# A change to a kernel

A Trainium2 kernel in raw Bass. Each change is traced through the code before it is run; then its result is given, and at the end why.

## The inputs

From the reference program:

~~~python
D_MODEL = 2048
BATCH = 1
SEQ = 256
DEPTH = 1
CHUNK = 64
Q_BLOCK = 128
SB_HEADS = 8
SB_HEAD_DIM = 128
D_SB = SB_HEADS * SB_HEAD_DIM
D_CONV = D_MODEL // 2
CONV_WIDTH = 31
D_FF = 4 * D_MODEL
EPS = 1e-6
IN_SPLITS = (D_SB, D_SB, D_SB, D_CONV, D_CONV, D_MODEL, D_MODEL)
D_IN = sum(IN_SPLITS)
MEM_LEN = 256
RMS_EPS = 1e-6
DN_HEAD_DIM = 128
DN_WIDTH = D_MODEL // 2
DN_HEADS = DN_WIDTH // DN_HEAD_DIM
DN_CONV = 4
DN_CHUNK = 64
RW_HEAD_DIM = 64
RW_WIDTH = D_MODEL - DN_WIDTH
RW_HEADS = RW_WIDTH // RW_HEAD_DIM
RW_DECAY_LORA = 64
RW_AAA_LORA = 64
RW_GATE_LORA = 128
RW_GN_EPS = 64e-5
DN_COLS = 4 * DN_WIDTH + 2 * DN_HEADS
RW_COLS = 3 * RW_WIDTH + RW_DECAY_LORA + RW_AAA_LORA + RW_GATE_LORA
IN_COLS = DN_COLS + RW_COLS
XA_HEADS = 4
XA_HEAD_DIM = 128
XA_WIDTH = XA_HEADS * XA_HEAD_DIM
FFN_HIDDEN = 4 * D_MODEL
_drawn_inputs = setup_inputs
def setup_inputs(seed=0):
    out = dict(first_inputs(seed))
    for name, value in second_inputs(seed + 1).items():
        if name != "x":
            out[name + "_2"] = value
    return out
def setup_inputs(seed=0):
    import zlib
    import numpy as np
    out = dict(_drawn_inputs(seed))
    spreads = {}
    factors = {'g_conv_ln': 3.865,
     'b_conv_ln': 4.654,
     'g_post_mix': 3.362,
     'g_pre_mlp': 3.772,
     'g_post_mlp': 4.06,
     'mix_norm_w_2': 4.854,
     'dn_norm_w_2': 64.0,
     'rw_w2_2': 64.0,
     'rw_a0_2': 5.393,
     'rw_a2_2': 5.964,
     'rw_k_k_2': 64.0,
     'rw_k_a_2': 8.0,
     'rw_ln_w_2': 175.908,
     'rw_ln_b_2': 200.0,
     'xa_norm_w_2': 42.911,
     'mem_norm_w_2': 43.053,
     'ffn_norm_w_2': 35.328,
     'final_norm_w_2': 21.082}
    for name, (base, spread) in spreads.items():
        noise = np.random.default_rng([zlib.crc32(name.encode()), seed]).standard_normal(out[name].shape)
        drawn = base * np.exp(spread * noise) if base else spread * noise
        out[name] = jnp.asarray(drawn.astype(out[name].dtype))
    for name, factor in factors.items():
        out[name] = (out[name] * factor).astype(out[name].dtype)
    return out
~~~

## The kernel

This version passes the check below. Parts that the changes do not touch are left out, as marked.

~~~python
from contextlib import ExitStack
import numpy as np
import concourse.bass as bass
from concourse import mybir
F32 = mybir.dt.float32
F32R = mybir.dt.float32r
ALU = mybir.AluOpType
ACT = mybir.ActivationFunctionType
AX = mybir.AxisListType
P = 128
T = 256
D = 2048
DT = D // P
EPS = 1e-6
PAD = 4
COLS = T + PAD
BW = 256
KG = 4
RING = 4
# ... lines 20 to 41 left out
DN_H, RW_H, RW_D = 8, 16, 64
RW_DECAY = float(np.exp(-0.5))
# ... lines 44 to 47 left out
    before = (i[:, None] < i[None, :]).astype(np.float32)
# ... lines 49 to 62 left out
class Gemm:
    def __init__(self, plan, name, w, k, n0, n, x, kind, dst, x_from=0, bias=None, k0=0, apart=P, norm=None):
        self.name, self.w, self.n0, self.x, self.kind, self.dst = name, w, n0, x, kind, dst
        self.k0, self.x_from, self.bias, self.apart, self.norm = k0, x_from, bias, apart, norm
        self.groups = k // (P * KG)
        self.blocks = n // BW
        self.b0, self.s0, self.sum0, self.sq0 = plan.blocks, plan.slabs, plan.sums, plan.squares
        self.unroll = 4 if self.groups == 1 else 2
        self.turn = self.unroll * self.groups
        plan.blocks += self.blocks
        plan.slabs += self.blocks * self.groups
        plan.sums += self.blocks if kind != "store" else 0
        plan.squares += self.blocks if kind == "relu2" else 0
        plan.stages.append(self)
        assert self.s0 % RING == 0 and self.turn % RING == 0
    def slab(self, i, block, j):
        o = block * self.groups + j
        return o % RING, self.s0 // RING + i * (self.turn // RING) + o // RING, self.s0 + i * self.turn + o
# ... lines 81 to 85 left out
    def done(self, ins, name, r=0):
        self.n += 1
        assert self.at(name, r) == self.n, (name, r, self.names[(self.n - 1) % len(self.names)])
        ins.then_inc(self.sem, 1)
    def wait(self, eng, name, r=0):
        eng.wait_ge(self.sem, self.at(name, r))
# ... lines 92 to 95 left out
def build_program(nc, a, out):
    plan = Plan()
    ctx = ExitStack()
    with ctx:
# ... lines 100 to 107 left out
        def sem(name):
            return ctx.enter_context(nc.semaphore(name))
        raw = at("raw", [P, RING, KG, BW], F32)
        hi = at("hi", [P, RING, KG, BW], F32R)
        lo = at("lo", [P, RING, KG, BW], F32R)
        half = at("half", [P, 2, T], F32)
        sq = at("sq", [P, 2, T], F32)
# ... lines 115 to 118 left out
        xa = at("xa", [P, DT, 2 * T], F32R)
        xb_at = top[0]
        xb = at("xb", [P, DT, 2 * T], F32R)
        work_at = top[0]
        work = at("work", [P, 64, COLS], F32)
# ... lines 124 to 130 left out
        def const(name):
            return cst[:, CONSTS.index(name), :]
        def v1(name, i=0):
            return vec[:, V1[name] + i:V1[name] + i + 1]
        pg = ctx.enter_context(nc.psum_tensor("pg", [P, 2, 2, 2 * T], F32))
        p4 = ctx.enter_context(nc.psum_tensor("p4", [P, 4, 512], F32))
        ps = [p4[:, n] for n in range(4)]
# ... lines 138 to 186 left out
        def act_link(ins):
            seq["act"] += 1
            ins.then_inc(act_seq, 1)
            nc.scalar.wait_ge(act_seq, seq["act"])
        def run_blocks(eng, n, unroll, body, after=None, each=None):
# ... lines 192 to 236 left out
        def split_hi(act, g, i, v, each=None):
# ... lines 238 to 244 left out
        def take_half(act, g, i, v):
# ... lines 246 to 251 left out
            else:
                for t in range(2):
                    c = g.bias + 2 * (i * g.unroll + v) + t
                    ins = nc.scalar.activation(half[:, t], pg[:, par, t, T:2 * T], ACT.Identity,
                                               bias=vec[:, bass.ds(c, 1)])
                ins.then_inc(half_out, 1)
        def gemm_act(act, g, after=None, follows=None, each=None):
            def block(i, v):
                split_hi(act, g, i, v + 1, each)
                take_half(act, g, i, v)
            run_blocks(act, g.blocks - 1, g.unroll, block, after, each)
            if follows:
                split_hi(act, follows, 0, 0, each)
            n = g.blocks - 1
            take_half(act, g, n // g.unroll, n % g.unroll)
            if after:
                after(n)
        def split_lo(dve, g, i, v, each=None):
# ... lines 270 to 321 left out
        def gemm_dve(dve, g, after=None, follows=None, each=None):
            def block(i, v):
                split_lo(dve, g, i, v + 1, each)
                evacuate(dve, g, i, v)
            run_blocks(dve, g.blocks - 1, g.unroll, block, after, each)
            if follows:
                split_lo(dve, follows, 0, 0, each)
            n = g.blocks - 1
            evacuate(dve, g, n // g.unroll, n % g.unroll)
            if after:
                after(n)
        def gemm_pe(pe, g, after=None, x_tiles=None, of=None, each=None):
            def block(i, v, waits=False):
                par = (g.b0 + v) % 2
                pe.wait_ge(evacuated, g.b0 + i * g.unroll + v + 1)
                for j in range(g.groups):
                    slot, turn, s = g.slab(i, v, j)
                    pe.wait_ge(hi_ready, s + 1)
                    if waits and of:
                        pe.wait_ge(evacuated, of.b0 + KG // 2 * (j + 1) + 2)
                    elif waits:
                        pe.wait_ge(x_ready, x_tiles + KG * (j + 1))
                    for t in range(2):
                        c = t * g.apart
                        for k in range(KG):
                            kk = g.x_from + j * KG + k
                            nc.tensor.matmul(pg[:, par, t, :], lhsT=hi[:, slot, k, c:c + P], rhs=g.x[:, kk, :],
                                             start=(j == 0 and k == 0), stop=False)
                    pe.wait_ge(lo_ready, s + 1 + RING)
                    for t in range(2):
                        c = t * g.apart
                        for k in range(KG):
                            kk = g.x_from + j * KG + k
                            ins = nc.tensor.matmul(pg[:, par, t, 0:T], lhsT=lo[:, slot, k, c:c + P],
                                                   rhs=g.x[:, kk, 0:T], start=False,
                                                   stop=(j == g.groups - 1 and k == KG - 1))
                    ins.then_inc(slab_used, 1)
                    if each:
                        each()
            if x_tiles is not None or of:
                for v in range(g.unroll):
                    block(0, v, waits=(v == 0))
                    if after:
                        after(v)
                rest = g.blocks - g.unroll
                run_blocks(pe, rest, g.unroll, lambda i, v: block(i + 1, v),
                           (lambda t: after(t + g.unroll)) if after else None, each)
            else:
                run_blocks(pe, g.blocks, g.unroll, block, after, each)
# ... lines 371 to 443 left out
        def mem_act(act, k):
# ... lines 445 to 447 left out
            nc.scalar.activation(xb[:, k, 0:T], work[:, MEM + k, PAD:COLS], ACT.Copy,
                                 scale=v2("mem_norm_w_2", k)).then_inc(mem_hi, 1)
# ... lines 450 to 461 left out
            nc.tensor.matmul(ps[1][:, 0:T], lhsT=const("ones"), rhs=work[:, MEM_SUM, PAD:COLS], start=True,
                             stop=True).then_inc(mem_sum, 1)
        def norm_pool(pool, n, each=None):
# ... lines 465 to 478 left out
            nc.tensor.matmul(ps[0][:, 0:T], lhsT=const("ones"), rhs=sq_sum[:, :], start=True, stop=True).then_inc(norm_sum, 1)
# ... lines 480 to 523 left out
                ins = nc.tensor.matmul(ps[0][:, 0:T], lhsT=const("ones"), rhs=sq[:, k % 2],
                                       start=(k == 0), stop=(k == DT - 1))
# ... lines 526 to 528 left out
        def norm_split_dve(dve, m, x, src, off, tile0, gain, x_tiles, tmp=half, k0=0, k1=DT):
# ... lines 530 to 599 left out
        def skip(n):
            for _ in range(n):
                yield
# ... lines 603 to 651 left out
                nc.tensor.matmul(ps[1][:, P:T], lhsT=const("ones"), rhs=la[:, T:3 * P], start=False,
                                 stop=True).then_inc(att_s, 1)
        def att_act(act, m):
            h = m // 2
            if m % 2 == 0 and h > 0:
                act.wait_ge(att_o, h)
                nc.scalar.activation(xb[:, h - 1, 0:T], ps[3][:, 0:T], ACT.Copy).then_inc(att_hi, 1)
            if h >= SB_H:
                return
            if m % 2 == 0:
# ... lines 662 to 664 left out
                nc.scalar.activation(vt[:, :, :], ps[2][:, 0:T].rearrange("p (a b) -> p a b", a=2),
                                     ACT.Copy).then_inc(att_vt, 1)
# ... lines 667 to 669 left out
                nc.scalar.activation(la[:, :], la[:, :], ACT.Ln, bias=1.0).then_inc(att_ln, 1)
            else:
                act.wait_ge(att_t, h + 1)
                nc.scalar.activation(la[:, :], zs[:, :], ACT.Exp).then_inc(att_a, 1)
        def att_dve(dve, m):
# ... lines 675 to 681 left out
            if m % 2 == 0:
# ... lines 683 to 685 left out
                nc.vector.tensor_scalar(zs[:, :], ps[0][:, 0:3 * P], SB_D ** -0.5, None, ALU.mult).then_inc(att_zs, 1)
# ... lines 687 to 689 left out
                nc.vector.tensor_tensor(diag(la), diag(la), both("before"), ALU.mult).then_inc(att_sp, 1)
# ... lines 691 to 701 left out
                    ins = nc.tensor.matmul(ps[0][:, 0:T], lhsT=const("ones"), rhs=work[:, TY + c, PAD:COLS],
                                           start=(c == 0), stop=(c == 7))
# ... lines 704 to 707 left out
                    ins = nc.tensor.matmul(ps[1][:, 0:T], lhsT=const("ones"), rhs=work[:, 16 + c, PAD:COLS],
                                           start=(c == 0), stop=(c == 7))
                ins.then_inc(ln_var, 1)
        def ln_act(act, m):
            if m == 0:
                act.wait_ge(ln_mid, 1)
                nc.scalar.activation(ln_tmp, conv_y, ACT.Square).then_inc(ln_sq, 1)
            if m == 2:
                act.wait_ge(ln_var, 1)
                act_link(nc.scalar.activation(rs[:, :], ps[1][:, 0:T], ACT.Ln, scale=1.0 / CV, bias=EPS))
                nc.scalar.activation(rs[:, :], rs[:, :], ACT.Exp, scale=-0.5).then_inc(ln_std, 1)
            if m == 3:
                act.wait_ge(ln_y, 1)
                for c in range(8):
                    ins = nc.scalar.activation(work[:, 16 + c, PAD:COLS], work[:, TY + c, PAD:COLS], ACT.Sigmoid,
                                               scale=v1("g_conv_ln", c), bias=v1("b_conv_ln", c))
                ins.then_inc(ln_sig, 1)
            if m == 5:
                act.wait_ge(ln_f, 1)
                nc.scalar.activation(xb[:, 8:16, 0:T], conv_y, ACT.Copy).then_inc(ln_hi, 1)
# ... lines 728 to 749 left out
        def pair(x, m, a0=0, a1=T):
            return x[:, 2 * m:2 * m + 2, a0:a1]
        def merge_act(act, m):
            if m >= 0:
                act.wait_ge(merged, m + 1)
                nc.scalar.activation(pair(xa, m), pair(gates(TGS), m), ACT.Copy).then_inc(merged_hi, 1)
        def merge_dve(dve, m):
            if m >= 1:
                dve.wait_ge(merged_hi, m)
                nc.vector.tensor_tensor(pair(xa, m - 1, T, 2 * T), pair(gates(TGS), m - 1),
                                        pair(xa, m - 1).bitcast(F32), ALU.subtract).then_inc(x_ready, 2)
# ... lines 761 to 766 left out
        def v2(name, i=0):
            c = NV1 + V2[name] + i
# ... lines 769 to 777 stand in the diff
        g_rv = Gemm(plan, "rw v", w2in, D, 4112 + 2048, 1024, xa, "normed", (work, RV, PAD), norm=4)
        g_oa = Gemm(plan, "w_out dn", a["w_out_2"], D // 2, 0, D, xb, "add", (resid, 0, 0))
# ... lines 780 to 786 left out
        def over(name, shape, region, byte):
            start = {"xa": xa_at, "xb": xb_at, "work": work_at}[region]
# ... lines 789 to 795 stand in the diff
        dn_xt = slot("dn_xt", 3)
        dn_nm, dn_tt = (over(f"dn_{x}", [P, 8, HALF], "xb", 4096 * n) for n, x in ((4, "nm"), (5, "tt")))
# ... lines 798 to 806 left out
        gt, gc, eg, nbeg = small[:, 0:32], small[:, 32:48], small[:, 48:64], small[:, 64:80]
        ea, rw_mid, fac, omka = small[:, 80:81], small[:, 81:97], small[:, 97:105], small[:, 105:113]
        al = small[0:DN_H, 113:115]
        rw_c = over("rw_c", [P, 16, P + 1], "work", 8 * COLS * 4)
        rw_ep = over("rw_ep", [P, 16, P + 1], "work", 0)
# ... lines 812 to 817 stand in the diff
        rw_tt = over("rw_tt", [P, 8, HALF], "work", GA * COLS * 4)
        rw_kk = over("rw_kk", [P, 8, T], "xb", 16384)
        rw_a = over("rw_a", [P, 8, T], "xb", 16384 + 8192)
# ... lines 821 to 930 left out
        class Trio:
            def __init__(self, name, pe, dve, act, pool=None):
                self.pool = Steps(sem(f"{name}_pool"), pool) if pool else None
                self.pe, self.dve, self.act = (Steps(sem(f"{name}_{e}"), x) for e, x in
                                               (("pe", pe), ("dve", dve), ("act", act)))
                self.first = self.dve
# ... lines 937 to 943 stand in the diff
            nc.vector.tensor_tensor(work[:, pair, PAD:COLS], work[:, pair, PAD:COLS],
                                    dnc[:, conv_at(m):conv_at(m) + 2], ALU.mult).then_inc(dn_silu, 1)
        def conv_dve(dve, m):
            dve.wait_ge(evacuated, dn_block(m) + 3)
            for j in range(4):
                for c in (2 * m, 2 * m + 1):
                    acc = dnc[:, conv_at(m) + c % 2]
                    x = work[:, c, PAD - 3 + j:PAD - 3 + j + T]
                    if j == 0:
                        ins = nc.vector.tensor_scalar(acc, x, v2("dn_conv_w_2", c), None, ALU.mult)
                    else:
                        ins = nc.vector.scalar_tensor_tensor(out=acc, in0=x, scalar=v2("dn_conv_w_2", 24 * j + c),
                                                             in1=acc, op0=ALU.mult, op1=ALU.add)
                    if j < 3:
                        seq["dve"] += 1
                        ins.then_inc(dve_seq, 1)
                if j < 3:
                    dve.wait_ge(dve_seq, seq["dve"])
            ins.then_inc(dn_acc, 1)
        def conv_act(act, m):
            act.wait_ge(dn_acc, m + 1)
            pair = slice(2 * m, 2 * m + 2)
            nc.scalar.activation(work[:, pair, PAD:COLS], dnc[:, conv_at(m):conv_at(m) + 2], ACT.Sigmoid).then_inc(dn_sig, 1)
        z_pair = lambda v: work[:, DZ + 2 * v:DZ + 2 * v + 2, PAD:COLS]
        def z_act(act, v):
            act.wait_ge(evacuated, dn_block(12 + v) + 3)
            if v:
                act.wait_ge(z_done, v)
            nc.scalar.activation(shift_d[:, :, :], z_pair(v), ACT.Sigmoid).then_inc(z_sig, 1)
        def z_dve(dve, v):
# ... lines 974 to 1029 stand in the diff
            act.wait_ge(masks_in, 32)
            GT.act.done(nc.scalar.activation(gb, gb, ACT.Sigmoid), "beta")
            GT.dve.wait(act, "dt")
            act_link(nc.scalar.activation(s8, ga, ACT.Abs))
# ... lines 1034 to 1044 stand in the diff
            GT.dve.done(nc.vector.tensor_scalar(ga, ga, al[:, 1:2], None, ALU.add), "dt")
            GT.act.wait(dve, "ln")
            GT.dve.done(nc.vector.scalar_tensor_tensor(out=s8, in0=ga, scalar=0.0, in1=s8, op0=ALU.max, op1=ALU.add), "soft")
# ... lines 1048 to 1067 stand in the diff
                for n, x in enumerate((s8, gb)):
# ... lines 1069 to 1078 stand in the diff
                  ["e", "eq", "v", "k"] + inv_act + ["v0", "s1", "v1"])
        quad = lambda n: p4[:, n:n + 2, :].rearrange("p a (b c) -> p (a b) c", b=4)
# ... lines 1081 to 1083 left out
        def dn_pe(pe, r):
            H = 4 * r
            q2 = lambda base, n: p4[:, base + n // 4, (n % 4) * P:(n % 4 + 1) * P]
# ... lines 1087 to 1093 stand in the diff
            for n, (hh, c) in enumerate(units):
                col = gt[:, 16 + 8 * c + H + hh:16 + 8 * c + H + hh + 1]
# ... lines 1096 to 1106 left out
            for n, (hh, c) in enumerate(units):
                ins = nc.tensor.matmul(q2(0, n), lhsT=chunk(DK + H + hh, c), rhs=chunk(DQ + H + hh, c), start=True, stop=True)
# ... lines 1109 to 1114 stand in the diff
            DN.dve.wait(pe, "attn", r)
            for hh in range(4):
# ... lines 1117 to 1150 left out
        def dn_act(act, r):
            H = 4 * r
# ... lines 1153 to 1159 left out
            for n, (hh, c) in enumerate(units):
                beta = gt[:, 16 + 8 * c + H + hh:16 + 8 * c + H + hh + 1]
# ... lines 1162 to 1177 left out
        def dn_dve(dve, r):
            H = 4 * r
# ... lines 1180 to 1191 left out
            DN.pe.wait(dve, "kk", r)
# ... lines 1193 to 1222 left out
        DF = Trio("dnf", ["sum"], ["o1", "o2", "lo"], ["sq", "ln", "root", "hi"])
# ... lines 1224 to 1229 left out
        def dnf_pe(pe):
            yield
            DF.act.wait(pe, "sq")
            DF.pe.done(eight("ones", dn_sq), "sum")
            yield
        def dnf_act(act):
# ... lines 1236 to 1238 left out
            DF.pe.wait(act, "sum")
            DF.act.done(nc.scalar.activation(dn_rr[:, :, :], all4, ACT.Ln, scale=1.0 / 128, bias=EPS), "ln")
            DF.act.wait(act, "ln")
            DF.act.done(nc.scalar.activation(dn_rr[:, :, :], dn_rr[:, :, :], ACT.Exp, scale=-0.5), "root")
            yield
        def dnf_dve(dve):
            yield from skip(3)
            DF.act.wait(dve, "root")
# ... lines 1247 to 1250 left out
            DF.dve.wait(dve, "o1")
            DF.dve.done(nc.vector.tensor_tensor(dn_o, dn_o, work[:, DZ:DZ + 8, PAD:COLS], ALU.mult), "o2")
            yield
        def dn_hi_act(act):
            DF.dve.wait(act, "o2")
            DF.act.done(nc.scalar.activation(xb[:, 0:8, 0:T], dn_o, ACT.Copy), "hi")
        def dn_lo_dve(dve):
            DF.act.wait(dve, "hi")
            DF.dve.done(nc.vector.tensor_tensor(xb[:, 0:8, T:2 * T], dn_o, xb[:, 0:8, 0:T].bitcast(F32), ALU.subtract), "lo")
# ... lines 1260 to 1265 left out
        def step_of(gen):
            return lambda: next(gen, None)
        def rest_of(gen):
# ... lines 1269 to 1277 stand in the diff
        C = lambda x, a_, b_: x[:, :, a_:b_]
        ctok = lambda x, a_: x[:, :, a_:a_ + P].rearrange("p (j c) t -> p j c t", c=2)
# ... lines 1280 to 1282 left out
        def shift_dve(dve, g, first, shifted, m):
            dve.wait_ge(evacuated, g.b0 + m + 3)
            t0 = first + 2 * m
            dve_link(nc.vector.tensor_tensor(shift_d[:, :, :], work[:, t0:t0 + 2, PAD - 1:COLS - 1],
                                             work[:, t0:t0 + 2, PAD:COLS], ALU.subtract))
            for j in range(2):
                x = work[:, t0 + j, PAD:COLS]
                ins = nc.vector.scalar_tensor_tensor(out=x, in0=shift_d[:, j], scalar=v2("rw_mu_2", t0 - RR + j), in1=x,
                                                     op0=ALU.mult, op1=ALU.add)
            ins.then_inc(shifted, 1)
            dve.wait_ge(shifted, m + 1)
# ... lines 1294 to 1297 left out
        vt_of = lambda m, n: rw_vt[:, 2 * m:2 * (m + n)].rearrange("p j c t -> p (j c) t")
        def turn_v_pe(pe, m, out):
            pe.wait_ge(v_shifted, m + 1)
            for n in range(4):
                ins = nc.tensor.transpose(out[:, n * P:(n + 1) * P], chunk(RV + 2 * m + n // 2, n % 2), const("ident"))
            return ins
        def rwp_pe(pe):
            DF.act.wait(pe, "ln")
            pe.wait_ge(lora_in, 16 * 4)
            RP.act.wait(pe, "tanh")
            for h in range(2):
                if h:
                    RP.act.wait(pe, "wa0")
                for j in range(4):
                    for n, half_ in enumerate((slice(0, 64), slice(64, P))):
                        ins = nc.tensor.matmul(all4[:, 4 * n + j], lhsT=rw_lw[h][half_, j * P:(j + 1) * P],
# ... lines 1314 to 1325 stand in the diff
            RP.act.wait(pe, "bonus")
            RP.dve.wait(pe, "kappa")
            for n, src in enumerate((rw_a, rw_k)):
                for j in range(8):
                    ins = nc.tensor.transpose(p4[:, 2 * n + j // 4, (j % 4) * P:(j % 4 + 1) * P], src[:, j, 0:P],
                                              const("ident"))
# ... lines 1332 to 1341 stand in the diff
            yield
        def rwp_act(act):
            def gates_in(h):
                RP.pe.wait(act, f"wa{h}")
                for j in range(4):
                    i = 4 * h + j
                    nc.scalar.activation(rw_c[:, 2 * i:2 * i + 2, 1:P + 1], all4[:, j].rearrange("p (c t) -> p c t", c=2),
# ... lines 1349 to 1354 stand in the diff
            yield
            dn_hi_act(act)
            yield
            act.wait_ge(k_shifted, 4)
            for j in range(8):
                ins = nc.scalar.activation(rw_kk[:, j], rw_k[:, j], ACT.Copy, scale=v2("rw_k_k_2", j))
            RP.act.done(ins, "kkr")
# ... lines 1362 to 1386 stand in the diff
            RP.pe.wait(act, "bt")
# ... lines 1388 to 1396 stand in the diff
        def rwp_dve(dve):
            def scan(h):
                RP.act.wait(dve, f"wa{h}")
                for c in range(8 * h, 8 * h + 8):
                    ins = nc.vector.tensor_tensor_scan(rw_c[:, c, 1:P + 1], const("ones"), rw_c[:, c, 1:P + 1], 0.0, ALU.mult,
                                                       ALU.add)
# ... lines 1403 to 1409 left out
            yield
            RP.dve.wait(dve, "scan1")
# ... lines 1412 to 1431 stand in the diff
            dve.wait_ge(r_shifted, 4)
            RP.dve.wait(dve, "k")
# ... lines 1434 to 1438 left out
            dve_link(nc.vector.tensor_tensor(fac, rw_ep[:, 0:16:2, P], rw_em[:, 1:16:2, 0], ALU.mult))
            RP.dve.wait(dve, "bonus")
# ... lines 1441 to 1447 stand in the diff
            yield
        MATS = [("ba", rw_a, rw_kk), ("ka", work[:, RK:RK + 8, PAD:COLS], rw_kk), ("br", rw_a, work[:, RR:RR + 8, PAD:COLS]),
# ... lines 1450 to 1544 left out
        def beside_pe(pe, r):
            if r:
# ... lines 1547 to 1555 stand in the diff
            yield
            if r:
# ... lines 1558 to 1569 left out
        def rw_pe(pe, r):
            if not r:
                RP.act.wait(pe, "vt2")
                RP.dve.wait(pe, "rho")
# ... lines 1574 to 1587 left out
        def ba_act(act, r, upper):
            ba, q = rw_mat["ba"], pgq(1) if r else quad(2)
            if not upper:
                RM.pe.wait(act, "ba", r)
# ... lines 1592 to 1599 left out
        def tail_act(act, r):
# ... lines 1601 to 1615 left out
            for j in range(2):
                ins = nc.scalar.activation(rw_st[:, j], st_bank[:, 64 * j:64 * j + 64], ACT.Copy,
                                           scale=fac[:, 2 * r + j:2 * r + j + 1])
# ... lines 1619 to 1629 left out
        def rw_act(act, r, tails):
# ... lines 1631 to 1633 left out
            for i, _ in enumerate(inverse_act(act, RW, r, rw_xx, rw_tt, rw_xt)):
                if r and i in TAIL_AT:
                    next(tails[r - 1])
                if not r and i == 4:
                    RP.pe.wait(act, "vt3")
# ... lines 1639 to 1650 left out
        def rw_dve(dve, r):
            masked = lambda name: (lambda o, i, p_, c_: nc.vector.tensor_tensor(
                o, i, const(name)[p_, None, c_].to_broadcast([64, 8, c_.stop - c_.start]), ALU.mult))
            if not r:
                RM.act.wait(dve, "ba", 0)
                inverse_m0_dve(RW, 0, rw_mat["ba"], rw_nm)
# ... lines 1657 to 1662 stand in the diff
                    RM.pe.wait(dve, "ka", r)
                    RM.dve.done(two_parts(masked("before"), "ka", pgq(0)), "ka", r)
# ... lines 1665 to 1667 left out
                if i == 10 and r < 3:
                    RM.act.wait(dve, "ba", r + 1)
# ... lines 1670 to 1675 left out
        def rw_pool(pool, r):
# ... lines 1677 to 1682 left out
            RM.act.wait(pool, "ba", r)
# ... lines 1684 to 1691 left out
                    RW.pool.done(nc.gpsimd.tensor_tensor(rw_nm[l % 2][:, four], rw_mat["ba"][:, four, LOW], mask(l),
                                                         ALU.mult), f"m{l}{s_}", r)
# ... lines 1694 to 1698 left out
        def rwn_pe(pe):
# ... lines 1700 to 1702 left out
            RN.act.wait(pe, "sq")
            RN.pe.done(eight("ones_head", rw_v), "var")
            yield
            RN.act.wait(pe, "ln")
# ... lines 1707 to 1712 left out
        def rwn_act(act):
# ... lines 1714 to 1718 left out
            RN.act.wait(act, "ln")
# ... lines 1720 to 1723 left out
        def rwn_dve(dve):
# ... lines 1725 to 1729 left out
            RN.act.wait(dve, "root")
# ... lines 1731 to 1870 left out
        def _(pool):
# ... lines 1872 to 1888 left out
            pool.wait_ge(dn_silu, 12)
# ... lines 1890 to 1902 left out
        def _(act):
# ... lines 1904 to 1919 left out
            for c in range(8):
                ins = nc.scalar.activation(work[:, TB + c, PAD:COLS], work[:, TB + c, PAD:COLS], ACT.Sigmoid,
                                           bias=v1("b_in", 32 + c))
# ... lines 1923 to 1963 left out
            root = root_later(act, 2)
# ... lines 1965 to 1970 left out
                next_act(act, 1, 4, q, mix_w)
            def mix_root():
# ... lines 1973 to 1986 stand in the diff
            rest_of(core)
            tails = [tail_act(act, r) for r in range(4)]
# ... lines 1989 to 1999 left out
            root = root_later(act, 6)
# ... lines 2001 to 2005 left out
        def _(dve):
# ... lines 2007 to 2078 left out
            next_dve(dve, 2, 3, mix_w)
            dve.wait_ge(kv_out, 16)
# ... lines 2081 to 2096 stand in the diff
            gemm_dve(dve, g_vz, lambda v: vz_dve(dve, v), follows=g_rl, each=step_of(core))
            def after_lora(m):
                z_dve(dve, 3)
                dve.wait_ge(z_done, 4)
                shift_dve(dve, g_rl, RL, l_shifted, 0)
# ... lines 2102 to 2108 stand in the diff
            tail = rwn_dve(dve)
            gemm_dve(dve, g_oa, follows=g_ob, each=step_of(tail))
# ... lines 2111 to 2126 left out
        def _(pe):
# ... lines 2128 to 2157 left out
            norm_total(pe, 3)
            def mix_total():
# ... lines 2160 to 2167 stand in the diff
            gemm_pe(pe, g_rk, each=step_of(core))
            gemm_pe(pe, g_rr, each=step_of(core))
# ... lines 2170 to 2173 left out
            DF.dve.wait(pe, "lo")
# ... lines 2175 to 2177 left out
            RN.dve.wait(pe, "lo")
# ... lines 2179 to 2214 left out
~~~

## The check

Each version is built for the chip and then run in the instruction-level simulator with its race detector on. The run must end, and the outputs must be finite and agree with the reference within bounds. A version can fail by a data race, a semaphore race, a deadlock, NaN or inf, wrong values, a read of memory that it has not written, or a refusal by the build. The simulator fills memory that was never written with NaN and refuses most reads of bytes that still belong to an earlier tile. The race detector takes semaphore waits and drains, with what follows from them, as order. Queue order serves between TensorE's matmuls and transposes, except in the row-tile case below; on another engine it does not order a compute instruction's write after an earlier compute instruction's read, whatever the distance. It also counts as data races, when nothing orders them, two engines on one PSUM bank and 32-partition quadrant, reads included; two matmuls from different row tiles of one tiling mode into one bank and quadrant; and two Pool instructions in which different Q7 cores both read or both write the same 16 partitions, the cores being counted from each operand's start partition. A wait on an engine's compute instruction covers its earlier compute instructions. Most reads of SBUF or PSUM bytes last written under another tensor's name are refused, padding included.

## Change 1, to the kernel above

~~~diff
--- before.py
+++ after.py
@@ -769,9 +769,9 @@
             return vec[:, c:c + 1]
         w2in = a["w_in_2"]
         DQ, DK, DV, DZ, RR, RK, RV, RL, RG, GA, GB = 0, 8, 16, 24, 32, 40, 48, 56, 57, 58, 59
-        g_dn = Gemm(plan, "dn", w2in, D, 0, 2560, xa, "normed", (work, DQ, PAD), norm=4)
+        g_dn = Gemm(plan, "dn", w2in, D, 0, 2048, xa, "normed", (work, DQ, PAD), norm=4)
         g_gab = Gemm(plan, "gab", w2in, D, 4096, BW, xa, "normed", (work, GA, PAD), apart=DN_H, norm=4)
-        g_vz = Gemm(plan, "dn vz", w2in, D, 2560, 1536, xa, "normed", (work, DQ + 20, PAD), norm=4)
+        g_vz = Gemm(plan, "dn vz", w2in, D, 2048, 2048, xa, "normed", (work, DV, PAD), norm=4)
         g_rl = Gemm(plan, "rw lora", w2in, D, 4112 + 3072, BW, xa, "normed", (work, RL, PAD), norm=4)
         g_rk = Gemm(plan, "rw k", w2in, D, 4112 + 1024, 1024, xa, "normed", (work, RK, PAD), norm=4)
         g_rr = Gemm(plan, "rw r", w2in, D, 4112, 1024, xa, "normed", (work, RR, PAD), norm=4)
@@ -789,7 +789,7 @@
             return at(name, shape, F32, start + byte)
         masks = over("masks", [P, LEVELS, HALF], "work", 60 * COLS * 4)
         dnc = over("dnc", [P, 24, T], "xb", 0)
-        dn_rn = over("dn_rn", [P, 2, 2 * T], "xb", 24576)
+        dn_rn = over("dn_rn", [P, 4, 2 * T], "xb", 24576)
         slot = lambda name, n: over(name, [P, 8, P], "xb", 4096 * n)
         dn_at_, dn_n, dn_e, dn_v = (slot(f"dn_{x}", n) for n, x in ((0, "attn"), (1, "n"), (6, "e"), (7, "v")))
         dn_xx = over("dn_xx", [P, 2, 2, 4, HALF], "xb", 4096 * 2)
@@ -812,6 +812,7 @@
         rw_em = over("rw_em", [P, 16, P + 1], "work", 16 * COLS * 4)
         rw_d = over("rw_d", [P, 8, T], "work", 24 * COLS * 4)
         rw_bn = rw_d
+        rw_kf = over("rw_kf", [P, 8, T], "work", 0)
         rw_vt = over("rw_vt", [P, 8, 2, P], "work", 8 * COLS * 4)
         rw_bt = over("rw_bt", [P, 8, P], "work", 16 * COLS * 4)
         rw_kt = over("rw_kt", [P, 8, P], "work", 16 * COLS * 4 + 4096)
@@ -937,7 +938,7 @@
         dn_acc, dn_sig, dn_silu = sem("dn_acc"), sem("dn_sig"), sem("dn_silu")
         z_sig, z_done = sem("z_sig"), sem("z_done")
         dn_block = lambda m: g_dn.b0 + m if m < g_dn.blocks else g_vz.b0 + m - g_dn.blocks
-        conv_at = lambda m: 18 if m == 10 else 2 * m
+        conv_at = lambda m: {10: 22, 11: 18}.get(m, 2 * m)
         def silu_dve(dve, m):
             pair = slice(2 * m, 2 * m + 2)
             dve.wait_ge(dn_sig, m + 1)
@@ -974,56 +975,55 @@
             dve.wait_ge(z_sig, v + 1)
             nc.vector.tensor_tensor(z_pair(v), z_pair(v), shift_d[:, :, :], ALU.mult).then_inc(z_done, 1)
         def vz_dve(dve, v):
-            if v == 1:
-                silu_dve(dve, 10)
-            if v < 2:
-                conv_dve(dve, 10 + v)
-            elif v == 2:
-                silu_dve(dve, 11)
-            else:
-                z_dve(dve, v - 3)
+            if v < 4:
+                conv_dve(dve, 8 + v)
+            if 1 <= v < 5:
+                silu_dve(dve, 7 + v)
+            if v >= 5:
+                z_dve(dve, v - 5)
         def vz_act(act, v):
-            if v < 2:
-                conv_act(act, 10 + v)
-            else:
-                z_act(act, v - 2)
-        L2 = Trio("l2", ["sum"], ["done"], ["sq", "root"])
+            if 1 <= v < 5:
+                conv_act(act, 7 + v)
+            if v >= 5:
+                z_act(act, v - 5)
+        L2 = Trio("l2", ["sum"], ["done"], ["sq0", "sq1", "root"])
         GT = Trio("gates2", ["t", "gc"], ["dt", "soft", "g", "t", "gc", "nbeg"], ["beta", "ln", "ea", "eg"])
-        l2_sq = [sq[:, :, :], over("l2_sq", [P, 2, T], "xb", 28672)[:, :, :]]
-        def l2_pe(pe, m):
-            b = m - 7
-            if 0 <= b < 4:
-                L2.act.wait(pe, "sq", b)
-                if b:
-                    L2.act.wait(pe, "root", b - 1)
-                for n in range(2):
-                    ins = nc.tensor.matmul(ps[n], lhsT=const("ones"), rhs=l2_sq[n].rearrange("p a b -> p (a b)"),
-                                           start=True, stop=True)
-                L2.pe.done(ins, "sum", b)
-        def l2_act(act, m):
-            b = m - 7
-            if 0 <= b < 4:
-                L2.pe.wait(act, "sum", b)
-                if b:
-                    L2.dve.wait(act, "done", b - 1)
-                act_link(nc.scalar.activation(dn_rn[:, :, :], p4[:, 0:2, :], ACT.Ln, bias=EPS))
-                L2.act.done(nc.scalar.activation(dn_rn[:, :, :], dn_rn[:, :, :], ACT.Exp, scale=-0.5), "root", b)
-            b = m - 6
-            if 0 <= b < 4:
-                act.wait_ge(dn_silu, b + 5)
-                for n in range(2):
-                    h = 2 * b + n
-                    ins = nc.scalar.activation(l2_sq[n], work[:, DQ + h:DQ + h + 9:8, PAD:COLS], ACT.Square)
-                L2.act.done(ins, "sq", b)
-        def l2_dve(dve, m):
-            b = m - 7
-            if 0 <= b < 4:
-                L2.act.wait(dve, "root", b)
-                dve.wait_ge(dn_silu, b + 5)
-                q, k = (work[:, t + 2 * b:t + 2 * b + 2, PAD:COLS] for t in (DQ, DK))
-                nc.vector.scalar_tensor_tensor(out=q, in0=q, scalar=128 ** -0.5, in1=dn_rn[:, :, 0:T],
-                                               op0=ALU.mult, op1=ALU.mult)
-                L2.dve.done(nc.vector.tensor_tensor(k, k, dn_rn[:, :, T:2 * T], ALU.mult), "done", b)
+        l2_sq = over("l2_sq", [P, DN_H, 2, T], "work", RR * COLS * 4)
+        def l2_square(act, pair):
+            act.wait_ge(dn_silu, pair + 5)
+            for h in (2 * pair, 2 * pair + 1):
+                ins = nc.scalar.activation(l2_sq[:, h], work[:, DQ + h:DQ + h + 9:8, PAD:COLS], ACT.Square)
+            L2.act.done(ins, f"sq{pair % 2}", pair // 2)
+        def l2_sum(pe, b):
+            L2.act.wait(pe, "sq1", b)
+            for n in range(4):
+                ins = nc.tensor.matmul(ps[n], lhsT=const("ones"), rhs=l2_sq[:, 4 * b + n].rearrange("p a b -> p (a b)"),
+                                       start=True, stop=True)
+            L2.pe.done(ins, "sum", b)
+        def l2_root(act, b):
+            L2.pe.wait(act, "sum", b)
+            if b:
+                L2.dve.wait(act, "done", b - 1)
+            act_link(nc.scalar.activation(dn_rn[:, :, :], p4[:, :, :], ACT.Ln, bias=EPS))
+            L2.act.done(nc.scalar.activation(dn_rn[:, :, :], dn_rn[:, :, :], ACT.Exp, scale=-0.5), "root", b)
+        def l2_scale(dve, b):
+            L2.act.wait(dve, "root", b)
+            dve.wait_ge(dn_silu, 2 * b + 6)
+            q, k = (work[:, t + 4 * b:t + 4 * b + 4, PAD:COLS] for t in (DQ, DK))
+            nc.vector.scalar_tensor_tensor(out=q, in0=q, scalar=128 ** -0.5, in1=dn_rn[:, :, 0:T],
+                                           op0=ALU.mult, op1=ALU.mult)
+            L2.dve.done(nc.vector.tensor_tensor(k, k, dn_rn[:, :, T:2 * T], ALU.mult), "done", b)
+        def l2_first_pe(pe):
+            l2_sum(pe, 0)
+            yield
+        def l2_first_act(act):
+            yield
+            l2_root(act, 0)
+            yield
+        def l2_first_dve(dve):
+            yield from skip(2)
+            l2_scale(dve, 0)
+            yield
         ga, gb, s8 = work[0:DN_H, GA, PAD:COLS], work[0:DN_H, GB, PAD:COLS], dn_s8[0:DN_H, :]
         def gates_act(act):
             blocks_out(act, g_gab)
@@ -1034,11 +1034,12 @@
             act_link(nc.scalar.activation(s8, s8, ACT.Exp, scale=-1.0))
             GT.act.done(nc.scalar.activation(s8, s8, ACT.Ln, bias=1.0), "ln")
             GT.act.done(nc.scalar.activation(ea[0:DN_H, :], al[:, 0:1], ACT.Exp), "ea")
-            yield
-            yield
+            yield from skip(6)
             GT.pe.wait(act, "gc")
             GT.act.done(nc.scalar.activation(eg, ps[3][:, 0:16], ACT.Exp), "eg")
-            yield
+            yield from skip(2)
+            l2_root(act, 1)
+            yield from skip(2)
         def gates_dve(dve):
             blocks_out(dve, g_gab)
             dve.wait_ge(masks_in, 32)
@@ -1048,20 +1049,22 @@
             GT.dve.wait(dve, "soft")
             GT.act.wait(dve, "ea")
             GT.dve.done(nc.vector.tensor_scalar(s8, s8, ea[0:DN_H, :], -1.0, ALU.mult, ALU.mult), "g")
-            yield
+            yield from skip(4)
             GT.pe.wait(dve, "t")
             GT.dve.done(nc.vector.tensor_copy(gt, ps[2][:, 0:32]), "t")
-            yield
+            yield from skip(2)
             GT.pe.wait(dve, "gc")
             GT.act.wait(dve, "eg")
             GT.dve.done(nc.vector.tensor_copy(gc, ps[3][:, 0:16]), "gc")
             GT.dve.wait(dve, "gc")
             GT.dve.done(nc.vector.scalar_tensor_tensor(out=nbeg, in0=gt[:, 16:32], scalar=-1.0, in1=eg, op0=ALU.mult,
                                                        op1=ALU.mult), "nbeg")
+            yield from skip(3)
+            l2_scale(dve, 1)
             yield
         def gates_pe(pe):
-            yield
-            L2.dve.wait(pe, "done", 3)
+            yield from skip(3)
+            L2.dve.wait(pe, "done", 0)
             GT.dve.wait(pe, "g")
             GT.act.wait(pe, "beta")
             for c in range(2):
@@ -1069,10 +1072,13 @@
                     ins = nc.tensor.transpose(ps[2][:, 16 * n + 8 * c:16 * n + 8 * c + 8], x[:, c * P:(c + 1) * P],
                                               const("ident")[0:DN_H, 0:DN_H])
             GT.pe.done(ins, "t")
-            yield
+            yield from skip(2)
             GT.dve.wait(pe, "t")
             GT.pe.done(nc.tensor.matmul(ps[3][:, 0:16], lhsT=const("incl"), rhs=gt[:, 0:16], start=True, stop=True), "gc")
-            yield
+            yield from skip(2)
+            GT.dve.wait(pe, "nbeg")
+            l2_sum(pe, 1)
+            yield from skip(3)
         DN = Trio("dn",
                   ["row", "kk", "kq", "v", "k"] + inv_pe + ["v0", "s1", "m1", "v1", "o"],
                   ["min", "mask", "n", "n2", "attn", "qg"] + inv_dve + ["rhs1", "o"],
@@ -1087,7 +1093,7 @@
             if r:
                 DN.dve.wait(pe, "o", r - 1)
             else:
-                GT.dve.wait(pe, "nbeg")
+                L2.dve.wait(pe, "done", 1)
             for n, (hh, c) in enumerate(units):
                 col = gt[:, 8 * c + H + hh:8 * c + H + hh + 1]
                 nc.tensor.matmul(q2(0, n), lhsT=col.to_broadcast([P, P]), rhs=const("incl"), start=True, stop=True)
@@ -1109,6 +1115,7 @@
             DN.pe.done(ins, "kq", r)
             yield
             DN.dve.wait(pe, "n2", r)
+            pe.wait_ge(dn_silu, 10 + 2 * r)
             for n, (hh, c) in enumerate(units):
                 ins = nc.tensor.transpose(q2(2, n), chunk(DV + H + hh, c), const("ident"))
             DN.pe.done(ins, "v", r)
@@ -1269,9 +1276,9 @@
             for _ in gen:
                 pass
         rw_r, rw_k, rw_v = (work[:, t:t + 8, PAD:COLS] for t in (RR, RK, RV))
-        RP = Trio("rwp", ["wa0", "wa1", "kk", "bonus", "bt", "vt01", "vt2", "vt3"],
-                  ["scan0", "scan1", "sc", "kk", "ba", "alpha", "k", "beta", "bonus", "kappa", "rho", "bn", "bn3"],
-                  ["tanh", "wa0", "wa1", "kkr", "sq", "em", "ep", "max", "ln", "root", "kf", "bonus", "bt", "kt", "vt01", "vt2",
+        RP = Trio("rwp", ["wa0", "wa1", "kk", "vt01", "bonus", "bt", "vt2", "vt3"],
+                  ["scan0", "scan1", "sc", "k", "kk", "ba", "alpha", "beta", "bonus", "kappa", "rho", "bn", "bn3"],
+                  ["tanh", "wa0", "wa1", "kkr", "sq", "kf", "max", "ln", "root", "em", "ep", "vt01", "bonus", "bt", "kt", "vt2",
                    "vt3"])
         lora_in, zeroed = sem("lora_in"), sem("zeroed")
         l_shifted, k_shifted, r_shifted, v_shifted = [sem(n + "_shifted") for n in "lkrv"]
@@ -1314,12 +1321,16 @@
                                                rhs=work[half_, RL, PAD:COLS], start=True, stop=True)
                 RP.pe.done(ins, f"wa{h}")
                 yield from skip(2)
-            yield from skip(3)
+            yield from skip(4)
             RP.act.wait(pe, "wa1")
             RP.act.wait(pe, "sq")
             RP.pe.done(eight("ones_head", rw_d), "kk")
-            yield from skip(10)
+            yield from skip(12)
             RP.act.wait(pe, "max")
+            turn_v_pe(pe, 0, p4[:, 0])
+            RP.pe.done(turn_v_pe(pe, 1, p4[:, 1]), "vt01")
+            yield from skip(2)
+            RP.act.wait(pe, "vt01")
             RP.dve.wait(pe, "bonus")
             RP.pe.done(eight("ones_head", rw_d), "bonus")
             yield from skip(2)
@@ -1332,10 +1343,6 @@
             RP.pe.done(ins, "bt")
             yield from skip(2)
             RP.act.wait(pe, "kt")
-            turn_v_pe(pe, 0, p4[:, 0])
-            RP.pe.done(turn_v_pe(pe, 1, p4[:, 1]), "vt01")
-            yield from skip(3)
-            RP.act.wait(pe, "vt01")
             RP.pe.done(turn_v_pe(pe, 2, p4[:, 0]), "vt2")
             yield
             mat(pe, 0, 0)
@@ -1349,6 +1356,7 @@
                                          ACT.Sigmoid, bias=v2("rw_w0_2", i))
                     ins = nc.scalar.activation(rw_a[:, i], all4[:, 4 + j], ACT.Sigmoid, bias=v2("rw_a0_2", i))
                 RP.act.done(ins, f"wa{h}")
+            yield
             gates_in(0)
             yield from skip(2)
             gates_in(1)
@@ -1362,25 +1370,30 @@
             yield
             RP.act.wait(act, "kkr")
             RP.act.done(nc.scalar.activation(rw_d[:, :, :], rw_kk[:, :, :], ACT.Square), "sq")
+            yield
+            DF.dve.wait(act, "lo")
+            for j in range(8):
+                ins = nc.scalar.activation(rw_kf[:, j], rw_a[:, j], ACT.Identity, scale=v2("rw_k_a_2", j),
+                                           bias=omka[:, j:j + 1])
+            RP.act.done(ins, "kf")
             yield from skip(2)
-            RP.dve.wait(act, "sc")
-            RP.act.done(nc.scalar.activation(rw_em[:, :, :], rw_c[:, :, :], ACT.Exp, scale=RW_DECAY), "em")
-            DF.dve.wait(act, "lo")
-            RP.act.done(nc.scalar.activation(rw_ep[:, :, :], rw_c[:, :, :], ACT.Exp, scale=-RW_DECAY), "ep")
-            yield
             RP.pe.wait(act, "kk")
             RP.act.done(nc.scalar.activation(rw_d[:, :, :], all4, ACT.Relu, bias=-1e-24), "max")
             RP.act.wait(act, "max")
             RP.act.done(nc.scalar.activation(rw_d[:, :, :], rw_d[:, :, :], ACT.Ln, bias=1e-24), "ln")
+            yield
             RP.act.wait(act, "ln")
             RP.act.done(nc.scalar.activation(rw_d[:, :, :], rw_d[:, :, :], ACT.Exp, scale=-0.5), "root")
-            yield from skip(3)
-            RP.dve.wait(act, "kk")
-            for j in range(8):
-                ins = nc.scalar.activation(rw_d[:, j], rw_a[:, j], ACT.Identity, scale=v2("rw_k_a_2", j),
-                                           bias=omka[:, j:j + 1])
-            RP.act.done(ins, "kf")
-            yield from skip(7)
+            yield
+            RP.dve.wait(act, "sc")
+            RP.act.done(nc.scalar.activation(rw_em[:, :, :], rw_c[:, :, :], ACT.Exp, scale=RW_DECAY), "em")
+            yield
+            RP.dve.wait(act, "k")
+            RP.act.done(nc.scalar.activation(rw_ep[:, :, :], rw_c[:, :, :], ACT.Exp, scale=-RW_DECAY), "ep")
+            yield from skip(9)
+            RP.pe.wait(act, "vt01")
+            RP.act.done(nc.scalar.activation(vt_of(0, 2), quad(0), ACT.Copy), "vt01")
+            yield from skip(2)
             RP.pe.wait(act, "bonus")
             RP.act.done(nc.scalar.activation(rw_d[:, :, :], all4, ACT.Copy), "bonus")
             yield from skip(2)
@@ -1388,9 +1401,6 @@
             RP.act.done(nc.scalar.activation(rw_bt[:, :, :], quad(0), ACT.Copy), "bt")
             RP.act.done(nc.scalar.activation(rw_kt[:, :, :], quad(2), ACT.Copy), "kt")
             yield from skip(2)
-            RP.pe.wait(act, "vt01")
-            RP.act.done(nc.scalar.activation(vt_of(0, 2), quad(0), ACT.Copy), "vt01")
-            yield from skip(3)
             RP.pe.wait(act, "vt2")
             RP.act.done(nc.scalar.activation(vt_of(2, 1), quad(0)[:, 0:4], ACT.Copy), "vt2")
             yield
@@ -1412,20 +1422,19 @@
             dve_link(nc.vector.tensor_copy(rw_mid, rw_c[:, :, 64]))
             RP.dve.done(nc.vector.tensor_tensor(rw_c[:, :, :], rw_c[:, :, :], rw_mid[:, :, None].to_broadcast([P, 16, P + 1]),
                                                 ALU.subtract), "sc")
-            yield from skip(4)
+            yield from skip(2)
+            RP.act.wait(dve, "kf")
+            RP.dve.done(nc.vector.tensor_tensor(rw_k, rw_k, rw_kf[:, :, :], ALU.mult), "k")
+            yield from skip(3)
             RP.act.wait(dve, "root")
             RP.dve.done(nc.vector.tensor_tensor(rw_kk[:, :, :], rw_kk[:, :, :], rw_d[:, :, :], ALU.mult), "kk")
             yield
-            yield
-            RP.act.wait(dve, "kf")
             RP.dve.wait(dve, "kk")
             RP.dve.done(nc.vector.tensor_tensor(rw_a[:, :, :], rw_a[:, :, :], rw_kk[:, :, :], ALU.mult), "ba")
             yield
             RP.act.wait(dve, "ep")
             RP.dve.wait(dve, "ba")
             RP.dve.done(nc.vector.tensor_tensor(jc(rw_kk[:, :, :]), jc(rw_kk[:, :, :]), ctok(rw_ep, 0), ALU.mult), "alpha")
-            yield
-            RP.dve.done(nc.vector.tensor_tensor(rw_k, rw_k, rw_d[:, :, :], ALU.mult), "k")
             yield
             RP.dve.done(nc.vector.tensor_tensor(jc(rw_a[:, :, :]), jc(rw_a[:, :, :]), ctok(rw_em, 1), ALU.mult), "beta")
             yield
@@ -1441,7 +1450,7 @@
             RP.dve.done(nc.vector.tensor_tensor(jc(rw_k), jc(rw_k), ctok(rw_em, 1), ALU.mult), "kappa")
             yield
             RP.dve.done(nc.vector.tensor_tensor(jc(rw_r), jc(rw_r), ctok(rw_ep, 1), ALU.mult), "rho")
-            yield from skip(5)
+            yield from skip(6)
             RP.act.wait(dve, "bonus")
             dve.wait_ge(v_shifted, 3)
             RP.dve.done(nc.vector.tensor_tensor(rw_bn[:, 0:6], rw_bn[:, 0:6], rw_v[:, 0:6], ALU.mult), "bn")
@@ -1547,9 +1556,9 @@
                 yield from tail_pe(pe, r - 1)
                 RT.act.wait(pe, "r1", r - 1)
             else:
+                yield from skip(3)
+                RP.pe.done(turn_v_pe(pe, 3, pg[:, 0, 0]), "vt3")
                 yield from skip(2)
-                RP.pe.done(turn_v_pe(pe, 3, pg[:, 0, 0]), "vt3")
-                yield from skip(3)
                 RP.act.wait(pe, "vt3")
             mat(pe, 1, r)
             yield
@@ -1657,6 +1666,8 @@
             else:
                 RW.act.wait(dve, "xt", r - 1)
             for i, _ in enumerate(inverse_dve(dve, RW, r, rw_mat["ba"], rw_nm, rw_xx, rw_xt)):
+                if not i and not r:
+                    shift_dve(dve, g_rv, RV, v_shifted, 3)
                 if i == 4 and not r:
                     RP.dve.done(nc.vector.tensor_tensor(rw_bn[:, 6:8], rw_bn[:, 6:8], rw_v[:, 6:8], ALU.mult), "bn3")
                 if i == 6:
@@ -1973,14 +1984,24 @@
                 yield from skip(3)
                 norm_root(act, 4)
                 yield
-            def conv_l2(m):
-                conv_act(act, m)
-                l2_act(act, m)
-            gemm_act(act, g_dn, conv_l2, follows=g_gab, each=step_of(mix_root()))
-            gemm_act(act, g_gab, lambda m: l2_act(act, 10), follows=g_vz)
+            def after_qk(m):
+                if m:
+                    conv_act(act, m - 1)
+                if m >= 6:
+                    l2_square(act, m - 6)
+            gemm_act(act, g_dn, after_qk, follows=g_gab, each=step_of(mix_root()))
+            def after_gab(m):
+                conv_act(act, 7)
+                l2_square(act, 2)
+            first_heads = l2_first_act(act)
+            gemm_act(act, g_gab, after_gab, follows=g_vz, each=step_of(first_heads))
             core = dn_core(act, gates_act, dn_act, dnf_act, rwp_act)
-            gemm_act(act, g_vz, lambda v: vz_act(act, v), follows=g_rl, each=step_of(core))
-            gemm_act(act, g_rl, follows=g_rk, each=step_of(core))
+            def after_vz(v):
+                vz_act(act, v)
+                if not v:
+                    l2_square(act, 3)
+            gemm_act(act, g_vz, after_vz, follows=g_rl, each=step_of(core))
+            gemm_act(act, g_rl, lambda m: z_act(act, 3), follows=g_rk, each=step_of(core))
             gemm_act(act, g_rk, lambda m: None if m else lora_act(act), follows=g_rr, each=step_of(core))
             gemm_act(act, g_rr, follows=g_rv, each=step_of(core))
             gemm_act(act, g_rv, follows=g_oa, each=step_of(core))
@@ -2081,16 +2102,13 @@
             def mix_fold():
                 fold(dve, 1, 4)
                 yield
-            def conv_l2(m):
+            def after_qk(m):
+                conv_dve(dve, m)
                 if m:
                     silu_dve(dve, m - 1)
-                conv_dve(dve, m)
-                l2_dve(dve, m)
-            gemm_dve(dve, g_dn, conv_l2, follows=g_gab, each=step_of(mix_fold()))
-            def after_gab(m):
-                silu_dve(dve, 9)
-                l2_dve(dve, 10)
-            gemm_dve(dve, g_gab, after_gab, follows=g_vz)
+            gemm_dve(dve, g_dn, after_qk, follows=g_gab, each=step_of(mix_fold()))
+            first_heads = l2_first_dve(dve)
+            gemm_dve(dve, g_gab, lambda m: silu_dve(dve, 7), follows=g_vz, each=step_of(first_heads))
             core = dn_core(dve, gates_dve, dn_dve, dnf_dve, rwp_dve)
             dve_link(nc.vector.tensor_scalar(omka, vec[:, NV1 + V2["rw_k_a_2"]:NV1 + V2["rw_k_a_2"] + 8], -1.0, 1.0,
                                              ALU.mult, ALU.add))
@@ -2102,7 +2120,7 @@
             gemm_dve(dve, g_rl, after_lora, follows=g_rk, each=step_of(core))
             gemm_dve(dve, g_rk, lambda m: shift_dve(dve, g_rk, RK, k_shifted, m), follows=g_rr, each=step_of(core))
             gemm_dve(dve, g_rr, lambda m: shift_dve(dve, g_rr, RR, r_shifted, m), follows=g_rv, each=step_of(core))
-            gemm_dve(dve, g_rv, lambda m: shift_dve(dve, g_rv, RV, v_shifted, m), follows=g_oa, each=step_of(core))
+            gemm_dve(dve, g_rv, lambda m: shift_dve(dve, g_rv, RV, v_shifted, m) if m < 3 else None, follows=g_oa, each=step_of(core))
             rest_of(core)
             for r in range(4):
                 rw_dve(dve, r)
@@ -2160,8 +2178,8 @@
                 yield from skip(4)
                 norm_total(pe, 4)
                 yield
-            gemm_pe(pe, g_dn, lambda m: l2_pe(pe, m), x_tiles=96, each=step_of(mix_total()))
-            gemm_pe(pe, g_gab, lambda m: l2_pe(pe, 10))
+            gemm_pe(pe, g_dn, x_tiles=96, each=step_of(mix_total()))
+            gemm_pe(pe, g_gab, each=step_of(l2_first_pe(pe)))
             core = dn_core(pe, gates_pe, dn_pe, dnf_pe, rwp_pe)
             gemm_pe(pe, g_vz, each=step_of(core))
             gemm_pe(pe, g_rl, each=step_of(core))
~~~

### Trace

1. The diff, hunk by hunk.
- `g_dn` shrinks to 2048 columns (8 blocks of BW=256) and `g_vz` grows to 2048 columns at DV (8 blocks).
- `dn_rn` grows to [P,4,512] at xb byte 24576. `rw_kf` is new at work byte 0.
- `conv_at` maps 10 to 22 and 11 to 18.
- `vz_dve`/`vz_act` are rescheduled. L2 becomes two batches of four heads, with `l2_sq` at work tile RR.
- The gates generators gain skips and the second L2 batch; `dn_pe` waits on `L2 done 1` and on `dn_silu`.
- The RP name lists are reordered: kf early, em and ep later, vt01 before bonus.
- `turn_v_pe` 3 moves, and `shift_dve` v 3 moves into `rw_dve`.
- The drivers are rewired.

2. Does the Gemm arithmetic hold? Groups are 2048/512 = 4, unroll 2, turn 8. g_dn has 8 blocks and 32 slabs, g_gab 1 block and 4 slabs, g_vz 8 blocks and 32 slabs. The old total was 10+1+6 = 17 blocks and the new one is 8+1+8 = 17, so later b0 and s0 are unchanged. Each s0 stays divisible by 4. `run_blocks(blocks-1)` receives 7 where it received 9 and 5, odd in every case. Parity `(g.b0+v)%2` is kept by unroll 2. This closes.

3. Does `dn_block` match? m<8 gives g_dn.b0+m and m=8..15 gives g_vz.b0+m-8. DV=16 is tile pair 8, so conv 8+v follows g_vz block v. `z_act(v)` waits for block 12+v, which is g_vz block 4+v.
- The Vector after(v) at v=5,6,7 runs z_dve 0,1,2, and `after_lora` runs z_dve 3.
- The Scalar after(v) at v=5,6,7 runs z_act 0,1,2, and g_rl's after runs z_act 3. g_rl has one block, so it runs once.
- z_act(1) waits `z_done` 1, supplied by z_dve(0) at Vector's v=5.
- The order of z_dve 0..3 is kept.

4. Are the conv/silu counts in order? Vector issues conv 0, then conv 1 and silu 0, up to conv 7 and silu 6, then silu 7 after gab. In vz it issues conv 8; conv 9 and silu 8; conv 10 and silu 9; conv 11 and silu 10; then silu 11 at v=4. Scalar issues conv_act m-1 at m=1..7 (0..6), then 7 after gab, then 8..11 at v=1..4. Silu m-1 on Vector at block m needs the Scalar sigmoid at Scalar's block m, which needs conv m-1 from Vector's block m-1. No cycle. A semaphore-race question on `dn_acc`: its increments come from one queue, so order is kept. `conv_act` writes work pair m after conv m has read it, guarded by `dn_acc`.

5. Are the dnc slots free? Default 2m gives slots 0..19 for m=0..9. m=10 takes slots 22,23 and m=11 takes 18,19. Slot 18 belonged to m=9: conv 11 at v=3 overwrites it, and silu 9 read it at v=2 on the same engine. The check says queue order on another engine does not order a write after an earlier read. Is there a wait covering silu 9? Conv 11's first line is `dve.wait_ge(evacuated, dn_block(11)+3)`. The `evacuated` increments come from evacuation, apparently on Vector: the count b0+i+3 with an initial 2 covers this engine's own evacuation of block 3 of g_vz. That evacuation was issued after silu 9, and a wait on an engine's compute instruction covers its earlier compute instructions. Conv_act 9 read slot 18 before silu 9 through `dn_sig`, so it is covered. This closes.

6. Does `dn_rn` collide? Its bytes are 24576 + 4·512·4 = 8192, giving 24576..32767. In dnc, one slot is 1024 bytes and slot 24 ends at 24576, so there is no overlap. xb is 16·512·4 = 32768 bytes, and the end is exact. The old `l2_sq` at 28672 is gone. `dn_e` at slot n=6 starts at 24576 and `dn_v` at 28672; both overlap `dn_rn`. dn_dve and dn_act write them after PE work that follows `L2 done 1`. This closes.
- The other slots 0..5 (bytes 0..24575) overlap dnc, which is still live: V convs now run in g_vz blocks 0..4, slots 16..19, 22, 23 and 18, i.e. bytes 16384..20479 and 22528..24575. `dn_nm` is at 16384..20479 and `dn_tt` at 20480..24575.

7. Do those DN writes race V's conv? The core steps through `each` on g_vz, 4 steps per block (32 over g_vz). The gates take, on Vector, 4+2+3+1 = 10 yields; on PE 3+2+2+3 = 10; on Scalar 6+2+2 = 10. The first dn_dve step therefore starts at about step 10, near block 2 or 3. Writes to `dn_nm` come at the masked inverse ("m0"), after row, kk and kq. PE's `v` waits `dn_silu` 10 for r=0, i.e. silu 0..9, which covers V pairs 8,9 (DV+0..3) as required, and 12 for r=1. Silu 10 and 11 still read slots 22,23 and 18,19 at v=3 and v=4. Silu 11 is at Vector step about 20. The writer of `dn_nm` is left out; a pool stream prints `pool.wait_ge(dn_silu, 12)` in its own block. If Vector or Scalar writes these earlier, the waits or drains before them govern: `dn_xx` lies at 8192..16383, below slot 16. The exact step of the first `dn_nm`/`dn_tt` write is left out.

8. Could `pool.wait_ge(dn_silu, 12)` deadlock? Silu 11 runs at Vector's v=4 of g_vz, after about 20 core steps. If dn_dve waited on Pool before then, Vector would block. Here the old position had silu 11 at v=2 and DN began about step 3; new start is step 10 with silu 11 at step 20. The relative distance is 10 steps against roughly 9 before. The inverse follows min, mask, n, n2 and attn, and the lag is similar. PE's `dn_silu` 10 wait at r=0: silu 9 is at Vector v=2, needing g_vz block 2 from PE. PE's v transposes come at step 10 plus several yields, past block 2. PE block 3 steps run at 13..16; silu 9 needs Scalar's conv_act 9 at v=2, and all need only blocks up to 2. No cycle.

9. L2 batches. Who writes `l2_sq` and is its region free? RR is tile 32, and 8·2·256·4 = 16384 bytes against 32·1040 = 33280, up to tile 47.75; it spans tiles 32..47. RR and RK are evacuated in g_rr and g_rk, later. `l2_sum(1)` reads at PE gates step about 8 in g_vz, before g_rk. A Vector evacuation in g_rk is ordered after `L2 done 1`, which follows the root and the sum. The tiles' previous owners are work data such as gates; g_dn's x is xa and normed from resid. TB, TGS and TY placements are left out, but their last readers precede the norm and x_ready. However the check refuses most reads of bytes last written under another name: `l2_sq` is written in full by `l2_square` before reading.
- The pads do matter: each work tile is 260 columns, and `l2_sq` overwrites PAD columns of tiles 32..47. `shift_dve` reads `PAD-1` of RR and RK tiles: `work[:, t0:t0+2, PAD-1:COLS-1]`. Column 3 of tile 32 is byte offset 33280+12, inside `l2_sq`. The reference needs zero there under the name `work`.

10. Who restores the pads? `zeroed` is a semaphore declared at RP, and Pool lines 1872 to 1902 include `pool.wait_ge(dn_silu, 12)`, with surrounding lines left out. Does the zeroing come before or after `l2_sq`? dn_silu 12 comes at Vector's v=4. `l2_sum(1)` has been read at PE step about 7. Pads of tiles 0..23 must be zero before conv 0 reads `PAD-3`, so some zeroing occurs early. The earlier version never overlaid RR..RK pads before the shifts, on the printed lines, so one early zeroing would have sufficed. The diff changes no Pool line and adds no memset.

11. Is a late zeroing printed? `zeroed` appears only in the declaration, beside `lora_in`; by placement it may concern `rw_st` or the triangular matrices, whose overlays come later. The shifts of RK run at g_rk, with `dve.wait_ge(evacuated, ...)` as the only wait in `shift_dve`. Evacuation writes `(work, RK, PAD)` from column PAD on, so column 3 keeps the squares. The read at tile 40, column 3 is offset 40·1040+12 = 41612; `l2_sq` ends at 33280+16384 = 49664, so it lies inside. Every RR tile and RK tiles 40..47 start below 49664, tile 47 at 48880. All sixteen pads hold squares written under `l2_sq`.

12. The remaining RP order. `rw_kf` at work 0..8191 overlays tiles 0..7 (DQ), and `rw_ep` lies there from 0. kf waits `DF lo`; `k` reads it, and ep waits `k` before overwriting. em at tile 16 waits `sc`; kf reads `rw_a`, and `ba` waits `kk`, whose root follows kf on Scalar. vt01 writes `rw_vt` at tile 8 over `rw_c`; its Scalar wait on PE vt01 follows PE's `RP.dve` bonus only afterwards. `rw_c` was last read by ep and em on Scalar, and PE vt01 waits Scalar `max` only. Scalar's own write after its own ep read needs a wait that covers ep, or an explicit drain: Vector's `alpha` waits ep, but does a printed wait carry that to Scalar before vt01? That is a second suspicion; in its own step PE's vt01 waits for `max` and v_shifted 2. The v_shifted increments by Vector come in g_rv, and a wait on an engine's compute instruction covers its earlier compute instructions; this closes for v_shifted 2 if alpha precedes it, which an estimate of steps suggests.

13. Weighing. The count arithmetic, slots and L2 handshakes hold. The certain item is the pads: `shift_dve` on RK is reached in every schedule, reading column PAD-1 of tiles last written as `l2_sq`, with no printed rezeroing between. The forecast is a refused read of another tensor's bytes at the first k shift; an unordered pad memset would be the alternative.

Verdict before the run: it reads memory that it has not written, or goes out of bounds (chance of passing: 30 in 100).

### Result

The version read memory that it had not written, or went out of bounds.

~~~text
RuntimeError: Attempt to read data for sbuf tensor work_59 (id: 16) accessed memory that's potentially conflicting with
  - l2_sq_114 (line 107, 
~~~

## Trying a fix

Step 11 found it: the message's `work_59` is the tensor `shift_dve` reads at `PAD - 1`, and `l2_sq_114` its pads' last writer; the rest is cut. Keeping the squares in columns `PAD:COLS` of tiles 32 to 47 spares every pad, without a new memset or wait.

~~~diff
--- before.py
+++ after.py
@@ -989,15 +989,16 @@
         L2 = Trio("l2", ["sum"], ["done"], ["sq0", "sq1", "root"])
         GT = Trio("gates2", ["t", "gc"], ["dt", "soft", "g", "t", "gc", "nbeg"], ["beta", "ln", "ea", "eg"])
-        l2_sq = over("l2_sq", [P, DN_H, 2, T], "work", RR * COLS * 4)
+        l2_sq = lambda h: work[:, RR + 2 * h:RR + 2 * h + 2, PAD:COLS]
         def l2_square(act, pair):
             act.wait_ge(dn_silu, pair + 5)
             for h in (2 * pair, 2 * pair + 1):
-                ins = nc.scalar.activation(l2_sq[:, h], work[:, DQ + h:DQ + h + 9:8, PAD:COLS], ACT.Square)
+                ins = nc.scalar.activation(l2_sq(h), work[:, DQ + h:DQ + h + 9:8, PAD:COLS], ACT.Square)
             L2.act.done(ins, f"sq{pair % 2}", pair // 2)
         def l2_sum(pe, b):
             L2.act.wait(pe, "sq1", b)
             for n in range(4):
-                ins = nc.tensor.matmul(ps[n], lhsT=const("ones"), rhs=l2_sq[:, 4 * b + n].rearrange("p a b -> p (a b)"),
-                                       start=True, stop=True)
+                for t in range(2):
+                    ins = nc.tensor.matmul(ps[n][:, t * T:(t + 1) * T], lhsT=const("ones"), rhs=l2_sq(4 * b + n)[:, t],
+                                           start=True, stop=True)
             L2.pe.done(ins, "sum", b)
         def l2_root(act, b):
~~~

The squares now belong to `work` and leave columns 0 to 3 alone, so both shifts find the pads that the earlier version read. Eight heads take exactly 16 tiles. Two matmuls per bank each start a fresh, disjoint half, and the semaphore still rises on the last one. The remaining risk is a second fault behind the first: the reuse of `rw_c` by `rw_vt`, or left-out readers of tiles 32 to 47. Chance of passing: 77 in 100.

The patched version deadlocked.

~~~text
DeadlockException: Deadlock detected!
simulate(): machine quiescent with 46 timeline(s) still parked — deadlock:
  core 0 I-10792: parked on SemWait { wait: SyncWait { sync_type: semaphore, id: 198, ant_name: Some("v_shifted"), wait_mode: sem_ge_imm, wait_value: Some(3), wait_reg: None }, receive_overhead_ns: 7 }
  core 0 I-10794: parked on DeviceAcquire { device: Engine { engine: DVE, component: WAIT_STAGE }, role: OTHER, parts: DeviceParts { mask: 65535, mode: 0 } }
  core 0 I-10796: parked on DeviceAcquire { device: Engine { engine: DVE, component: WAIT_STAGE }, role: OTHER, parts: DeviceParts { mask: 65535, mode: 0 } }
  core 0 I-21096: parked on DeviceAcquire { device: Engine { engine: PE, component: WAIT_STAGE }, role: OTHER, parts: DeviceParts { mask: 65535, mode: 0 } }
[cut]
~~~

### A second try, on top of the first

The first fault is gone; one that it hid now shows. Vector waits for `v_shifted` 3, and only its own `shift_dve` raises it. This is the wait before `bn`. Four steps stand between shifts in `g_rv`, which follows 32+4+16+16 = 68 steps, so shift 2 comes after step 79 counted from 0 and `bn` needs step 80. That wait is reached past "bonus", whose chain crosses the new "vt01" and thus `v_shifted` 2, so `bn` stands after shift 1, at 76 to 79. The change's reordering and `skip(6)` put it there; which of the four steps rests on left-out yields. Four more steps give 80 to 83. PE's `vt2`, six steps behind "vt01", is late enough already. The listing is cut, so other parked waits are unseen.

~~~diff
--- before.py
+++ after.py
@@ -1452,5 +1452,5 @@
             yield
             RP.dve.done(nc.vector.tensor_tensor(jc(rw_r), jc(rw_r), ctok(rw_ep, 1), ALU.mult), "rho")
-            yield from skip(6)
+            yield from skip(10)
             RP.act.wait(dve, "bonus")
             dve.wait_ge(v_shifted, 3)
~~~

With ten steps `bn` follows Vector's own shift 2 and still precedes `rw_dve`, which keeps "bn" before "bn3" in the step list. No printed wait asks for "bn" before the core ends, so the delay should hold up no other engine. The step bounds cover all four possible places. A later race on overlaid buffers, or a wait behind the cut part, could still show. Chance of passing: 77 in 100.

The patched version passed the check.

The run confirms that both patches together pass in the simulator; none ran on a chip. It proves neither the exact place of `bn` nor that four more steps are the fewest. The numbers 79 and 80 assume one step per slab in the left-out `split_lo` and `run_blocks`. Both faults are cured without a new wait. The price is a second matmul per head in `l2_sum` and the loss of `bn`'s earlier place. The printed listing names no engine for the wait on `v_shifted` 3, and PE's `vt2` waits for the same count; that the parked wait is Vector's follows from the neighbouring entries parked on DVE's wait stage and from the run that passed with only `bn` moved.

## Why change 1 failed

The check refuses most reads of bytes last written under another tensor's name, padding included. Before the change the squares went to `sq` and an xb overlay, away from these pads. On a chip, by the code, the shift would mix squares into the first token; no chip run shows it. Second rule: an engine's wait on a count that only its own later instruction raises cannot end.

The trace in hindsight. The forecast was right. Steps 9 to 11 decided it, and their byte offsets recount correctly. Step 11 is false in "as the only wait in `shift_dve`": the function also has `dve_link` and `dve.wait_ge(shifted, m + 1)`; `evacuated` is only the wait printed before the pad read.

The trace missed the second fault. Step 12 weighed `v_shifted` 2 for `vt01`, but did not place Vector's own `bn`, which waits for `v_shifted` 3, against its third v shift.

Step 7 gives `dn_xx` an end of 16383, and step 6 ends `dn_nm` and `dn_tt` at 20479 and 24575, although `HALF` is not printed, so those extents were guesses. Step 6 also writes its sum as "24576 + 4·512·4 = 8192", where 8192 is only the length, and it places the V convs in g_vz blocks 0..4. By `if v < 4` the calls of `conv_dve` end with block 3; block 4 has only `conv_act` 11 on Scalar and silu 11 on Vector. With the slots counted from 0, as in step 5, it is slot 23, not slot 24, that ends at 24576. Steps 6 to 8 and 10 lean on left-out writers and Pool lines. Step 12's order of `alpha` before `v_shifted` 2 rested on an estimate of steps.

The first result settles that no rewrite of the pads under `work` saved the read. The patched version keeps the `vt01` order of step 12, the dnc slots and the Pool wait, so those doubts did not fail the check.

To carry over. When scratch is laid densely over padded tiles, compute whether it covers the pad columns and look for any later shifted read of them, since evacuations that start at `PAD` do not restore them. When steps of an interleaved generator move, place each wait again against the engine's own later increments.
